# A change to a kernel

A Trainium2 kernel in raw Bass. Each change is traced through the code before it is run; then its result is given, and at the end why.

## The inputs

From the reference program:

~~~python
D_MODEL = 1024
BATCH = 1
SEQ = 1024
DEPTH = 1
HEAD_DIM = 64
BLOCK_Q = 128
NORM_EPS = 1e-6
NEG_INF = -1e30
ATTN_SCALE = HEAD_DIM ** -0.5
SWA_HEADS = 4
SWA_KV_HEADS = 2
SWA_GROUP = SWA_HEADS // SWA_KV_HEADS
SWA_WINDOW = 128
FOX_HEADS = 4
SB_HEADS = 4
DSA_HEADS = 4
IDX_HEADS = 4
IDX_DIM = 64
IDX_SCALE = IDX_DIM ** -0.5
DSA_TOPK_MAX = 256
T5_BUCKETS = 32
T5_MAX_DISTANCE = 128
T5_HEADS = SWA_HEADS + DSA_HEADS
N_BRANCHES = 4
BRANCH_WIDTH = 4 * HEAD_DIM
N_GROUPS = 4
EXPERTS_PER_GROUP = 8
N_EXPERTS = N_GROUPS * EXPERTS_PER_GROUP
EXPERT_FF = 512
TOP_K_IN_GROUP = 2
MOE_BLOCK = 128
IN_COLS = sum(IN_SPLITS)
kernel_name = 'hybrid_gated_swa_fox_stickbreak_dsa_hmoe'
_drawn_inputs = setup_inputs
def setup_inputs(seed: int = 0) -> dict:
    key = jax.random.key(seed)
    ks = jax.random.split(key, 17)
    f32 = jnp.float32
    nrm = lambda k, shp: jax.random.normal(k, shp, f32)
    return {
        'x': nrm(ks[0], (BATCH, SEQ, D_MODEL)),
        'norm_mix_g': 1.0 + 0.02 * nrm(ks[1], (DEPTH, D_MODEL)),
        'w_in': nrm(ks[2], (DEPTH, D_MODEL, IN_COLS)) * D_MODEL ** -0.5,
        'forget_bias': jax.random.uniform(ks[3], (DEPTH, FOX_HEADS), f32, 1.0, 5.0),
        'attn_sinks': 0.5 * nrm(ks[4], (DEPTH, SWA_HEADS)),
        'qk_gain': 1.0 + 0.02 * nrm(ks[5], (DEPTH, 3, 2, HEAD_DIM)),
        'w_branch': nrm(ks[6], (DEPTH, N_BRANCHES, BRANCH_WIDTH, D_MODEL)) * BRANCH_WIDTH ** -0.5,
        'w_out': nrm(ks[7], (DEPTH, D_MODEL, D_MODEL)) * D_MODEL ** -0.5,
        't5_table': 0.5 * nrm(ks[8], (T5_BUCKETS, T5_HEADS)),
        'norm_ffn_g': 1.0 + 0.02 * nrm(ks[9], (DEPTH, D_MODEL)),
        'w_router_group': nrm(ks[10], (DEPTH, D_MODEL, N_GROUPS)) * D_MODEL ** -0.5,
        'b_router_group': 0.01 * nrm(ks[11], (DEPTH, N_GROUPS)),
        'w_router_expert': nrm(ks[12], (DEPTH, D_MODEL, N_EXPERTS)) * D_MODEL ** -0.5,
        'b_router_expert': 0.01 * nrm(ks[13], (DEPTH, N_EXPERTS)),
        'w_expert_up': nrm(ks[14], (DEPTH, N_EXPERTS, D_MODEL, 2 * EXPERT_FF)) * D_MODEL ** -0.5,
        'w_expert_down': nrm(ks[15], (DEPTH, N_EXPERTS, EXPERT_FF, D_MODEL)) * EXPERT_FF ** -0.5,
    }
def setup_inputs(seed=0):
    import zlib
    import numpy as np
    out = dict(_drawn_inputs(seed))
    spreads = {}
    factors = {'attn_sinks': 200.0, 'qk_gain': 4.021, 'b_router_group': 10.437, 'b_router_expert': 3.004}
    for name, (base, spread) in spreads.items():
        noise = np.random.default_rng([zlib.crc32(name.encode()), seed]).standard_normal(out[name].shape)
        drawn = base * np.exp(spread * noise) if base else spread * noise
        out[name] = jnp.asarray(drawn.astype(out[name].dtype))
    for name, factor in factors.items():
        out[name] = (out[name] * factor).astype(out[name].dtype)
    return out
~~~

## The kernel

This version passes the check below. Parts that the changes do not touch are left out, as marked.

~~~python
from contextlib import ExitStack, contextmanager
import numpy as np
import concourse.bass as bass
from concourse import mybir
ALU = mybir.AluOpType
ACT = mybir.ActivationFunctionType
AX = mybir.AxisListType.X
F32 = mybir.dt.float32
FR = mybir.dt.float32r
BF16 = mybir.dt.bfloat16
I32 = mybir.dt.int32
U32 = mybir.dt.uint32
P = 128
D = 1024
T = 1024
KC = D // P
NT = T // P
HALF = 512
HD = 64
# ... lines 20 to 36 left out
GROUPS, PER_GROUP, EXPERTS, FF = 4, 8, 32, 512
# ... lines 38 to 42 left out
FOUND = 4
# ... lines 44 to 46 left out
    def sem(name):
        made.append(nc.alloc_semaphore(name))
        return made[-1]
# ... lines 50 to 58 left out
        last = pe.matmul(out, a_lo, b_hi, start=False, stop=(k == len(lhs) - 1))
# ... lines 60 to 80 left out
        sem = top.enter_context(semaphores(nc))
# ... lines 82 to 102 left out
        sb = lambda n, s, d=F32: c.enter_context(nc.sbuf_tensor(n, s, d))
# ... lines 104 to 118 left out
def project(nc, a, ident, hT, stream, selm, sel_at, qkh, qkl, vtok):
# ... lines 120 to 123 left out
    with ExitStack() as c:
        sb = lambda n, s, d=F32: c.enter_context(nc.sbuf_tensor(n, s, d))
        sem = c.enter_context(semaphores(nc))
# ... lines 127 to 158 left out
        consts = sem("pj_consts")
        x_act = sem("pj_x_act")
        x_scaled = sem("pj_x_scaled")
        x_turned = sem("pj_x_turned")
# ... lines 163 to 198 left out
        def _(sp):
# ... lines 200 to 246 left out
            for k in range(QK_CHUNKS):
# ... lines 248 to 250 left out
                if k == IDX_Q + 1:
                    sp.wait_ge(stored, 32 * (IDX_Q + 2))
                    sp.wait_ge(v_multiplied, 2 * NT)
                    for part, qk in enumerate((qkh, qkl)):
                        rows = slice(part * HD, (part + 1) * HD)
# ... lines 256 to 375 left out
        def _(dve):
# ... lines 377 to 412 left out
            def add(u):
# ... lines 414 to 419 left out
                else:
                    dve.wait_ge(added, u)
                    dve.scalar_tensor_tensor(acc, r[u % 2][:, 0:W], iw[:, i, h:h + 1], acc, ALU.mult,
                                             ALU.add).then_inc(added, 1)
            accs = [selm[:, sel_at[i]:sel_at[i] + i + 1, :].rearrange("p b k -> p (b k)") for i in PICK_PAIRS[0]]
            rounds = [0]
            def pick_round():
                if rounds[0] == 0:
                    dve.wait_ge(consts, 7)
                    dve.wait_ge(added, 2 * NH)
                    for i in PICK_PAIRS[0]:
                        diagonal = selm[:, sel_at[i] + i, :]
                        dve.tensor_tensor(diagonal, diagonal, later[:, :], ALU.add).then_inc(picked, 1)
# ... lines 433 to 464 left out
        def _(pe):
            pe.wait_ge(consts, 6)
            def turn_x(t):
# ... lines 468 to 472 left out
                last.then_inc(x_turned, 1)
# ... lines 474 to 515 left out
            def v_tile(n, halves, w, between={}):
                rows = slice(n % NT * P, (n % NT + 1) * P)
# ... lines 518 to 560 left out
def select_and_gate(nc, a, hT, stream, slots, selm, sel_at, qkh, qkl, gatesT, crow, t5line):
    with ExitStack() as c:
        sb = lambda n, s, d=F32: c.enter_context(nc.sbuf_tensor(n, s, d))
        sem = c.enter_context(semaphores(nc))
# ... lines 565 to 609 left out
        def _(sp):
# ... lines 611 to 625 left out
            sp.dma_start(slots.far[:, :], a["t5_table"][last:last + 1, NH:2 * NH].to_broadcast([P, NH])).then_inc(bias_loaded, 16)
            sp.dma_start(slots.sink[:, :], a["attn_sinks"][0:1, 0:NH].to_broadcast([P, NH])).then_inc(bias_loaded, 16)
# ... lines 628 to 640 left out
        def _(pool):
# ... lines 642 to 648 left out
            def low(k):
                pool.wait_ge(w_high, GATE_PIECE + k + 1)
                w2 = wh[side(k)][:, :, :].rearrange("p k n -> p (k n)")
                pool.tensor_tensor(wl[side(k)][:, :, :].rearrange("p k n -> p (k n)"), raw[place(k)][:, :],
                                   w2.bitcast(F32), ALU.subtract).then_inc(w_low, 1)
# ... lines 654 to 691 left out
        def _(act):
            act.wait_ge(f_dve, 1)
            act.activation(fa[:, :], fg[:, :], ACT.Abs, bias=fbias[:, 0:1]).then_inc(f_act, 1)
            act.wait_ge(f_act, 1)
            act.activation(fa[:, :], fa[:, :], ACT.Exp, scale=-1.0).then_inc(f_act, 1)
            act.wait_ge(f_act, 2)
            act.activation(fa[:, :], fa[:, :], ACT.Ln, bias=1.0).then_inc(f_act, 1)
            def high(k):
                act.wait_ge(w_loaded[place(k)], raw_count(k))
                act.wait_ge(gated, k * 2 - 2)
                act.activation(wh[side(k)][:, :, :], raw[place(k)][:, :].rearrange("p (k n) -> p k n", k=KC),
                               ACT.Copy).then_inc(w_high, 1)
# ... lines 704 to 716 left out
        def _(dve):
# ... lines 718 to 721 left out
            dve.tensor_tensor(fg[:, :], f32(fhl[:, 0, :]), f32(fhl[:, 1, :]), ALU.add).then_inc(f_dve, 1)
            dve.wait_ge(f_dve, 1)
            dve.tensor_scalar(fb[:, :], fg[:, :], fbias[:, 0:1], 0.0, ALU.add, ALU.min).then_inc(f_dve, 1)
# ... lines 725 to 729 left out
            dve.tensor_tensor(fb[:, :], fb[:, :], fa[:, :], ALU.subtract).then_inc(f_dve, 1)
            dve.wait_ge(f_dve, 3)
            dve.tensor_tensor_scan(fg[:, :], fb[:, :], fb[:, :], 0.0, ALU.add, ALU.min).then_inc(f_dve, 1)
# ... lines 733 to 735 left out
            dve.tensor_tensor(fhl[:, 1, :], fg[:, :], f32(fhl[:, 0, :]), ALU.subtract).then_inc(f_dve, 1)
# ... lines 737 to 741 left out
            for number, pair in enumerate(PICK_PAIRS):
                pick_rounds = TOPK // 8
                accs = [selm[:, sel_at[i]:sel_at[i] + i + 1, :].rearrange("p b k -> p (b k)") for i in pair]
                if number == 0:
                    pick_rounds -= EARLY_ROUNDS
                    dve.sem_inc(picked, 2)
                else:
                    for i in pair:
                        diagonal = selm[:, sel_at[i] + i, :]
                        dve.tensor_tensor(diagonal, diagonal, later[:, :], ALU.add).then_inc(picked, 1)
                n += 2
                with dve.Fori(0, pick_rounds) as rnd:
                    for j, acc in enumerate(accs):
                        dve.wait_ge(picked, rnd * 4 + n - 1 + j)
                        dve.sem_inc(wait_carrier, 1)
                        dve.max(top8[j][:, :], acc).then_inc(picked, 1)
                    for j, acc in enumerate(accs):
                        dve.wait_ge(picked, rnd * 4 + n + 1 + j)
                        dve.sem_inc(wait_carrier, 1)
# ... lines 761 to 766 left out
                if number == 1:
# ... lines 768 to 773 left out
                    for h in range(NH):
                        half = slice(h % 2 * BAND, (h % 2 + 1) * BAND)
                        dve.tensor_scalar(slots.t5[:, NH + h, :], tp[2 + h // 2][:, half], slots.far[:, h:h + 1], None,
                                          ALU.subtract).then_inc(tiles_made, 1)
# ... lines 778 to 782 left out
        def _(pe):
            pe.sem_inc(gated, 2)
# ... lines 785 to 809 left out
        self.sem, self.n = sem, 0
# ... lines 811 to 818 left out
PER_KIND = NH * NT
# ... lines 820 to 828 left out
class HeadSlots:
    def __init__(self, nc, c, sem):
        sb = lambda n, s, d=F32: c.enter_context(nc.sbuf_tensor(n, s, d, side="right"))
# ... lines 832 to 835 left out
        self.far = sb("at_far", [P, NH])
# ... lines 837 to 845 left out
    def add(self, nc, c, numbers):
# ... lines 847 to 857 left out
def load_head(sp, slots, H, qkh, qkl, crow):
# ... lines 859 to 863 left out
    for half in range(2):
        rows = slice(half * HD, (half + 1) * HD)
        sp.dma_start(slots.q[s][rows, :].bitcast(F32), q[half]).then_inc(slots.loaded[s], 16)
        sp.dma_start(slots.kh[s][rows, :].bitcast(F32), k[0]).then_inc(slots.loaded[s], 16)
        if kind != "fox":
            sp.dma_start(slots.kl[s][rows, :].bitcast(F32), k[1]).then_inc(slots.loaded[s], 16)
# ... lines 870 to 877 left out
def mix(nc, a, ident, lg, slots, selm, sel_at, oh_at, oh, ol, qkh, qkl, vtok, crow, gatesT, out, h2d, landed, ring):
# ... lines 879 to 902 left out
    with ExitStack() as c:
        sb = lambda n, s, d=F32: c.enter_context(nc.sbuf_tensor(n, s, d))
        sem = c.enter_context(semaphores(nc))
# ... lines 906 to 931 left out
        t_all = c.enter_context(nc.psum_tensor("at_tps", [P, 2, 4, P], F32))
        o_all = c.enter_context(nc.psum_tensor("at_ops", [P, 2, HALF], F32))
# ... lines 934 to 967 left out
        yp = [t_all[:, :, :, :].rearrange("p s b n -> p (s b n)"), o_all[:, :, :].rearrange("p s n -> p (s n)")]
# ... lines 969 to 996 left out
        scaled = sem("or_scaled")
# ... lines 998 to 1040 left out
        def _(sp):
# ... lines 1042 to 1095 left out
            sp.dma_start(br[:, :], a["b_router"].to_broadcast([P, 36])).then_inc(small_loaded, 16)
# ... lines 1097 to 1099 left out
            sp.dma_start(g[:, :], a["norm_ffn_g"].to_broadcast([P, D])).then_inc(small_loaded, 16)
# ... lines 1101 to 1111 left out
        def _(pool):
# ... lines 1113 to 1117 left out
            for n in o_group.values():
                after_group(pool, copied, n)
                hi, lo, raw = o_parts(n)
                pool.tensor_tensor(lo, raw, hi.bitcast(F32), ALU.subtract).then_inc(o_low, 1)
        @block.scalar
        def _(act):
            def soften(u):
# ... lines 1125 to 1128 left out
                act.activation(t[u % 2][:, 0:W], s_ps[u % 2][:, 0:W], ACT.Sigmoid, scale=-1.0).then_inc(soft, 1)
            def weigh(u):
                kind, W = kind_of(u), len(keys(u)) * P
                done = weighed[u // PER_KIND]
                nm = negmax[u % 4][:, 0:1]
                after(act, shaped, u)
                if kind == "dsa":
                    act.activation(x[u % 2][:, 0:W], x[u % 2][:, 0:W], ACT.Exp, bias=nm, scale=-1.0).then_inc(done, 1)
                    return
                after_keys(act, turned, u - 2)
                if kind == "fox":
                    act.activation(x[u % 2][:, 0:W], s_ps[u % 2][:, 0:W], ACT.Exp, bias=nm).then_inc(done, 1)
                else:
                    act.activation(t[u % 2][:, BAND - W:BAND + 1], x[u % 2][:, BAND - W:BAND + 1], ACT.Exp, bias=nm,
                                   scale=-1.0, accum_out=den[u % 4][:, :]).then_inc(done, 1)
            def copy_turned(g, u):
                _, b, n = groups[g]
                done = copied[groups[g][0] // PER_KIND]
                after_group(act, turned, g)
                if b is None:
                    hi, _, raw = o_parts(g)
                    act.activation(hi, flat(t_ps[g % 2]), ACT.Copy)
                    act.activation(raw, flat(t_ps[g % 2]), ACT.Copy).then_inc(done, 1)
# ... lines 1152 to 1154 left out
                act.activation(pT[u % 2][:, b:b + n, :], t_ps[g % 2][:, 0:n, :], ACT.Copy).then_inc(done, 1)
            def wb_hi(k):
# ... lines 1157 to 1159 left out
                act.activation(wb[k % 2].high[:, :], wb[k % 2].raw[:, :], ACT.Copy).then_inc(wb_high, 1)
            def wo_hi(k):
                act.wait_ge(wo_loaded[k], 16)
                act.activation(wo[k].high[:, :], wo[k].raw[:, :], ACT.Copy).then_inc(wo_high, 1)
# ... lines 1164 to 1193 left out
            def invert(tile, total, scale, bias):
                act.activation(ls[:, tile:tile + 1], total, ACT.Ln, scale=scale, bias=bias).then_inc(rooted, 1)
                act.wait_ge(rooted, tile + 1)
                act.activation(rs[:, tile:tile + 1], ls[:, tile:tile + 1], ACT.Exp, scale=-0.5).then_inc(inverted, 1)
            def copy(tile, k0, k1, n):
# ... lines 1199 to 1201 left out
                act.activation(hT[tile % 2][:, k0:k1, :], tp[:, k0 * P:k1 * P].rearrange("p (k n) -> p k n", n=P),
                               ACT.Copy).then_inc(hT_made, 1)
# ... lines 1204 to 1216 left out
        def _(dve):
# ... lines 1218 to 1220 left out
            def shape(u):
# ... lines 1222 to 1224 left out
                S, X = s_ps[u % 2], x[u % 2]
                peak = negmax[u % 4][:, :]
                done = shaped[u // PER_KIND]
                if kind == "fox":
                    after(dve, logits, u)
                    dve.tensor_reduce(peak, S[:, 0:W], AX, ALU.max, negate=True).then_inc(done, 1)
                    return
                if kind == "sb":
# ... lines 1233 to 1242 left out
                    dve.tensor_tensor(X[:, 0:W], keep[u % 2][:, T - W + 1:T + 1], keep[u % 2][:, T - W:T],
                                      ALU.subtract).then_inc(done, 1)
                    return
                after_keys(dve, turned, u - 2)
                if kind == "swa":
# ... lines 1248 to 1250 left out
                    bias_and_peak(X[:, BAND - W:BAND], S[:, 0:W], slots.t5[:, h, BAND - W:], slots.sink_neg[:, h:h + 1],
                                  peak).then_inc(done, 1)
# ... lines 1253 to 1255 left out
                if i < 2:
                    bias_and_peak(X[:, 0:W], S[:, 0:W], T5[:, BAND - W:], -PICKED, peak).then_inc(done, 1)
# ... lines 1258 to 1263 left out
                bias_and_peak(X[:, n0:W], X[:, n0:W], sel[:, n0:W], part[u % 2][:, 0:1], peak).then_inc(done, 1)
            def finish(u):
# ... lines 1266 to 1270 left out
                done = finished[u // PER_KIND]
# ... lines 1272 to 1274 left out
                if kind == "sb":
                    dve.tensor_copy(place, O[:, 0:HD]).then_inc(done, 1)
# ... lines 1277 to 1280 left out
                dve.tensor_scalar(place, O[:, 0:HD], rden[u % 2][:, 0:1], None, ALU.mult).then_inc(done, 1)
# ... lines 1282 to 1290 left out
            def parts(tile, k0=0, k1=KC):
# ... lines 1292 to 1299 left out
                dve.tensor_tensor(ml[s][:, k0:k1, :], here, mh[s][:, k0:k1, :].bitcast(F32), ALU.subtract).then_inc(m_low, 1)
# ... lines 1301 to 1311 left out
            for n in range(NP):
# ... lines 1313 to 1326 left out
                dve.tensor_tensor(total, total, tmp[m % 2], ALU.add).then_inc(added, 1)
# ... lines 1328 to 1340 left out
            dve.tensor_tensor(wr[:, :, :], wr[:, :, :], gcol[:, :].unsqueeze(2).to_broadcast([P, KC, P]), ALU.mult).then_inc(scaled, 1)
            def add_x(tile, cols, n):
# ... lines 1343 to 1350 left out
                dve.tensor_tensor(x2[s][:, cols], yp[s][:, cols], xt[s][:, cols], ALU.add).then_inc(x2_made, 1)
# ... lines 1352 to 1358 left out
            def log(tile):
                dve.wait_ge(routed, tile + 1)
                dve.scalar_tensor_tensor(lg[:, tile, :], lp[tile % 2][:, 0:36], rs[:, tile:tile + 1], br[:, :], ALU.mult,
                                         ALU.add).then_inc(logged, 1)
# ... lines 1363 to 1372 left out
            dve.tensor_scalar(ss[:, LAST:LAST + 1], ss[:, LAST:LAST + 1], 1.0 / D, EPS, ALU.mult, ALU.add).then_inc(half_mean, 1)
# ... lines 1374 to 1377 left out
        def _(pe):
# ... lines 1379 to 1478 left out
            def route(tile, k0, k1, n):
                s = tile % 2
                pe.wait_ge(hT_made, n)
                pe.wait_ge(scaled, 1)
# ... lines 1483 to 1539 left out
        sb = lambda n, s, d=F32: c.enter_context(nc.sbuf_tensor(n, s, d))
# ... lines 1541 to 1545 left out
IN_ROUTE = (2, 3, 4, 5)
# ... lines 1547 to 1551 left out
def split_high(act, ring, slot, r):
    act.activation(ring.wh[r][:, :, :], ring.raw[slot][:, :, :], ACT.Copy).then_inc(ring.w_high, 1)
def split_low(dve, ring, slot, r):
    dve.tensor_tensor(ring.wl[r][:, :, :], ring.raw[slot][:, :, :], ring.wh[r][:, :, :].bitcast(F32),
                      ALU.subtract).then_inc(ring.w_low, 1)
def route_and_experts(nc, a, ident, lg, eblk, pairs, slots, h2d, out, ring, landed):
    with ExitStack() as c:
        sb = lambda n, s, d=F32: c.enter_context(nc.sbuf_tensor(n, s, d))
        sem = c.enter_context(semaphores(nc))
# ... lines 1561 to 1564 left out
        gsc = sb("rt_gsc", [P, NT, GROUPS])
        goh = sb("rt_goh", [P, NT, GROUPS])
# ... lines 1567 to 1580 left out
        before = sb("rt_before", [P, P], BF16)
        steps = sb("rt_steps", [P, NT])
        count = sb("rt_count", [P, EXPERTS])
        nblk = sb("rt_nblk", [P, EXPERTS])
        bend = sb("rt_bend", [P, EXPERTS])
        base = sb("rt_base", [P, EXPERTS])
# ... lines 1587 to 1592 stand in the diff
        number = sb("rt_number", [P, NT, 2], BF16)
        bcol = sb("rt_bcol", [P, 1])
        stride = sb("rt_stride", [P, EXPERTS])
        own = sb("rt_own", [P, 1])
# ... lines 1597 to 1604 left out
        FC = FF // P
        wh, wl = ring.wh, ring.wl
        w_loaded, w_high, w_low, used = ring.w_loaded, ring.w_high, ring.w_low, ring.used
        ids_x = [sb(f"ex_ids_x{s}", [P, 2], I32) for s in range(2)]
        ids_o = [sb(f"ex_ids_o{s}", [P, 2], I32) for s in range(2)]
        xg = [sb(f"ex_xg{s}", [P, D]) for s in range(2)]
        xa = [sb(f"ex_xa{s}", [P, D]) for s in range(2)]
        xh = [sb(f"ex_xh{s}", [P, KC, P], FR) for s in range(2)]
        xl = [sb(f"ex_xl{s}", [P, KC, P], FR) for s in range(2)]
        gl = sb("ex_gl", [P, FF])
        act_ = sb("ex_act", [P, FF])
# ... lines 1616 to 1619 left out
        upp = c.enter_context(nc.psum_tensor("ex_upp", [P, FF], F32))
        ap_ = c.enter_context(nc.psum_tensor("ex_ap", [P, FC, P], F32))
        yp = c.enter_context(nc.psum_tensor("ex_yp", [P, D], F32))
        ids_ps = c.enter_context(nc.psum_tensor("rt_ids", [P, FOUND, 2], F32))
# ... lines 1624 to 1630 stand in the diff
        row = ap_[0:1, 0, :]
        consts = sem("rt_consts")
        zeroed = sem("rt_zeroed")
        d = sem("rt_d")
        e_done = sem("rt_e_done")
        summed_up = sem("rt_summed_up")
# ... lines 1637 to 1642 stand in the diff
        placed = sem("rt_placed")
        cleared = sem("ex_cleared")
        ids_x_loaded = [sem(f"ex_ids_x_loaded{s}") for s in range(2)]
        ids_o_loaded = [sem(f"ex_ids_o_loaded{s}") for s in range(2)]
        gathered = [sem(f"ex_gathered{s}") for s in range(2)]
        scattered = [sem(f"ex_scattered{s}") for s in range(2)]
        wait_carrier = sem("ex_wait_carrier")
        x_turned = sem("ex_x_turned")
# ... lines 1651 to 1653 left out
        silu_done = sem("ex_silu_done")
        act_made = sem("ex_act_made")
        a_turned = sem("ex_a_turned")
        a_high = sem("ex_a_high")
# ... lines 1658 to 1664 stand in the diff
        position = lambda b, j: (b + 1) * PAIRS + j
        place = lambda s, j: ((s + 1) % 2 * PAIRS + j) % RAW
        SKIPPED = UP_PAIRS
        CONSTS = 16
        marks = {}
        @block.sync
        def _(sp):
# ... lines 1672 to 1675 left out
            sp.wait_ge(planned, 1)
            sp.wait_ge(gathered[0], 16)
            n = trips(sp)
            expert = lambda b: sp.value_load(eblk[0:1, bass.ds(b, 1)], min_val=0, max_val=EXPERTS - 1)
            def step(b, s):
                e = expert(b + 1)
                for j in range(PAIRS):
                    if j == UP_PAIRS:
                        e = expert(b)
                    sp.wait_ge(w_low, position(b, j) - RAW + 1)
                    load_pair(sp, a, ring, place(s, j), e, j)
# ... lines 1687 to 1694 left out
        def _(dve):
            dve.sem_inc(scaled, 1)
            dve.sem_inc(ring.w_low, FIRST)
            done = [0]
            def step(ins):
                done[0] += 1
                ins.then_inc(d, 1)
                dve.wait_ge(d, done[0])
# ... lines 1703 to 1717 left out
            dve.wait_ge(consts, 2)
# ... lines 1719 to 1734 left out
            dve.wait_ge(consts, CONSTS)
            dve.wait_ge(summed_up, 1)
            S = [P, EXPERTS, NT]
            step(dve.tensor_reduce(count[:, :].unsqueeze(2), sums.rearrange("p t e -> p e t"), AX, ALU.add))
            step(dve.tensor_tensor(cmp, count[:, :].unsqueeze(2).to_broadcast(S),
                                   steps[:, :].unsqueeze(1).to_broadcast(S), ALU.is_gt))
            step(dve.tensor_reduce(nblk[:, :].unsqueeze(2), cmp, AX, ALU.add))
            step(dve.tensor_tensor_scan(bend[:, :], nblk[:, :], nblk[:, :], 0.0, ALU.add, ALU.max))
            step(dve.tensor_tensor(base[:, :], bend[:, :], nblk[:, :], ALU.subtract))
            step(dve.scalar_tensor_tensor(base[:, :], base[:, :], float(P), to_end[:, :], ALU.mult, ALU.add))
            dve.wait_ge(ranked, 1)
            E = [P, NT, EXPERTS]
            step(dve.scalar_tensor_tensor(slot, ranks, P - 0.5, base[:, :].unsqueeze(1).to_broadcast(E), ALU.is_ge, ALU.mult))
            step(dve.tensor_tensor(slot, slot, ranks, ALU.add))
# ... lines 1749 to 1762 stand in the diff
                dve.wait_ge(ids_ready, b)
                find(b, shifted)
            find(0, posf)
            step(dve.scalar_tensor_tensor(bcmp[:, :], bend[:, :], bcol[:, 0:1], stride[:, :], ALU.is_le, ALU.mult))
            step(dve.tensor_reduce(ebcol[:, :], bcmp[:, :], AX, ALU.add))
            step(dve.tensor_tensor(ebcol[:, :], ebcol[:, :], own[:, :], ALU.add))
            marks["ebcol"] = done[0]
            number_tokens(0)
            step(dve.tensor_tensor(halfc[:, :], bend[0:1, EXPERTS - 1:EXPERTS].to_broadcast([1, MAX_BLOCKS // 2]),
                                   evens[:, :], ALU.is_gt))
            step(dve.tensor_reduce(half[:, :], halfc[:, :], AX, ALU.add))
            step(dve.tensor_scalar(pairs[:, :], half[:, :], -1.0, None, ALU.add))
            dve.wait_ge(row_made, 1)
            dve.tensor_copy(eblk[:, :], row[:, 0:MAX_BLOCKS + 2]).then_inc(planned, 1)
            find_next(1)
            step(dve.tensor_copy(pos[:, :, :], posf[:, :, :]))
            dve.wait_ge(e_done, 2)
            step(dve.tensor_reduce(gsum[:, :, :], gsc[:, :, :], AX, ALU.add))
            step(dve.reciprocal(pg[:, :, :], gsum[:, :, :]))
            step(dve.tensor_scalar(rsum[:, :, :], rinv[:, :, :], 1.0, None, ALU.add))
            step(dve.reciprocal(rsum[:, :, :], rsum[:, :, :]))
            number_tokens(1)
# ... lines 1785 to 1790 stand in the diff
            def low(b, s, j, skipped=0):
                dve.wait_ge(w_high, position(b, j) + 1 - skipped)
                split_low(dve, ring, place(s, j), place(s, j) % RING)
            def x_lo(b, s):
                dve.wait_ge(x_high, b + 1)
                dve.tensor_tensor(xl[s][:, :, :], xp[:, :, :], xh[s][:, :, :].bitcast(F32), ALU.subtract).then_inc(x_low, 1)
            def gate_up(b, last_up):
                dve.wait_ge(silu_done, b + 1)
                dve.wait_ge(used, last_up)
                dve.tensor_tensor(act_[:, :], upp[:, :], gl[:, :], ALU.mult).then_inc(act_made, 1)
            def a_lo(b, high=ah, low=al):
# ... lines 1802 to 1814 stand in the diff
            number_tokens(3)
            low(0, 0, 1)
            low(0, 0, 2)
            dve.wait_ge(planned, 1)
            n = trips(dve)
            with dve.Fori(0, n) as it:
                for s in range(2):
                    b = it * 2 + s
# ... lines 1823 to 1840 left out
        def _(pool):
            def const(ins):
                ins.then_inc(consts, 1)
# ... lines 1844 to 1861 left out
            const(pool.iota(number[:, :, 0], pattern=[[0, NT]], base=-P, channel_multiplier=1, **F))
            const(pool.iota(number[:, :, 1], pattern=[[P, NT]], base=P - T, channel_multiplier=0, **F))
            const(pool.iota(spot[:, :], pattern=[[1, P]], base=0, channel_multiplier=0, **F))
            const(pool.iota(bcol[:, :], pattern=[[0, 1]], base=-EXPERTS, channel_multiplier=1, **F))
            const(pool.iota(evens[:, :], pattern=[[2, MAX_BLOCKS // 2]], base=-EXPERTS, channel_multiplier=0, **F))
            for q in range(2):
                const(pool.iota(entry[:, q, :, 0], pattern=[[P, NT]], base=0, channel_multiplier=1))
            pool.dma_start(slots.rearrange("(p n) a -> p n a", p=P), empty[:, :, :]).then_inc(emptied, 16)
            pool.sem_inc(ring.w_loaded[0], 16)
# ... lines 1871 to 1877 stand in the diff
            def gather(s, loads):
                pool.wait_ge(ids_x_loaded[s], loads)
# ... lines 1880 to 1890 stand in the diff
                                        bass.IndirectOffsetOnAxis(ap=found[:, b:b + 1], axis=0), **rows).then_inc(gathered[b % 2], 16)
            def note(q, tiles):
                for t in tiles:
                    pool.indirect_dma_start(slots[:, :], bass.IndirectOffsetOnAxis(ap=pos[:, q, t:t + 1], axis=0),
                                            entry[:, q, t, :], None).then_inc(placed, 16)
# ... lines 1896 to 1901 left out
            pool.wait_ge(consts, CONSTS)
            pool.wait_ge(emptied, 16)
            pool.wait_ge(d, marks["entry"])
            note(0, range(0, 4))
            pool.wait_ge(x_turned, 1)
            gather_found(2)
            note(0, range(4, NT))
            pool.wait_ge(x_turned, 2)
# ... lines 1910 to 1944 stand in the diff
                pool.sem_inc(wait_carrier, 1)
            pool.wait_ge(ids_x_loaded[0], n * 16 + 16)
            pool.sem_inc(wait_carrier, 1)
        @block.scalar
        def _(act):
            act.sem_inc(ring.w_high, FIRST)
# ... lines 1951 to 1954 left out
            act.wait_ge(d, marks["group"])
            act.activation(gsc[:, :, :], gs[:, :, :], ACT.Exp).then_inc(e_done, 1)
            for p in IN_ROUTE[:3]:
                high_in_route(p)
# ... lines 1959 to 1964 stand in the diff
                act.wait_ge(used, position(b, j) - RING + 1)
                split_high(act, ring, place(s, j), place(s, j) % RING)
            def loads(it, s):
                return it * 16 + 16 + 16 * s
            def x_hi(b, s):
                act.wait_ge(x_turned, b + 1)
                act.activation(xh[s][:, :, :], xp[:, :, :], ACT.Copy).then_inc(x_high, 1)
            def silu(b):
                act.wait_ge(g_made, b + 1)
                act.activation(gl[:, :], gp[:, :], ACT.Silu).then_inc(silu_done, 1)
            def a_hi(b, high=ah):
# ... lines 1976 to 1986 stand in the diff
            high(0, 0, 1, 16)
# ... lines 1988 to 1994 stand in the diff
                    a_hi(b)
                    high(b, s, 4, loads(it, s))
                    high(b, s, 5, loads(it, s))
                    x_hi(b + 2, s)
                    high(b + 1, 1 - s, 0, loads(it + s, 1 - s))
                    silu(b + 1)
# ... lines 2001 to 2006 stand in the diff
            high(n * 2, 0, 5, loads(n, 0))
            def last_high(j):
                act.wait_ge(w_loaded[place(1, j)], loads(n, 1))
                act.wait_ge(used, position(n * 2, j - 1))
                split_high(act, ring, place(1, j), place(1, j) % RING)
            last_high(UP_PAIRS)
            silu(n * 2 + 1)
# ... lines 2014 to 2021 stand in the diff
                                      scale=ids_o[1][:, 1:2].bitcast(F32))
            last.then_inc(scaled, 1)
        @block.tensor
        def _(pe):
            pe.sem_inc(ring.used, FIRST)
            flat = lambda ap: ap.rearrange("p t e -> p (t e)")
            pe.wait_ge(consts, CONSTS)
            pe.wait_ge(d, marks["full"])
# ... lines 2030 to 2034 left out
            for t in range(NT - 1):
                for k in range(2):
                    earlier = full[:, k, t:t + 1, :].to_broadcast([P, NT - 1 - t, EXPERTS])
                    last = pe.matmul(ranks[:, t + 1:, :], ones[:, :], earlier, start=False,
# ... lines 2039 to 2057 stand in the diff
                for _ in range(n):
                    pe.matmul(gp[:, :], ones[:, :], full[:, :, :, :].rearrange("p k t e -> p (k t e)"), start=True, stop=True)
            def turn_x(b, s, gathers):
                pe.wait_ge(gathered[s], gathers)
                if not isinstance(b, int) or b > 0:
# ... lines 2063 to 2065 left out
                last.then_inc(x_turned, 1)
# ... lines 2067 to 2079 left out
            def up(b, s, first, r0, between=None):
# ... lines 2081 to 2083 left out
                for j in range(UP_PAIRS):
                    pe.wait_ge(w_low, first + j + 1)
                    products((r0 + j) % RING, (gp[:, :], upp[:, :]), (xh[s], xl[s]), j * PAIR, j, j == UP_PAIRS - 1, g_made)
                    if between is not None:
                        between(j)
            def down(b, s, between=None):
                pe.wait_ge(a_low, b + 1)
                pe.wait_ge(scaled, b + 1)
                for j in range(UP_PAIRS, PAIRS):
                    pe.wait_ge(w_low, position(b, j) + 1)
                    products(place(s, j) % RING, (yp[:, 0:HALF], yp[:, HALF:D]), (ah, al), (j - UP_PAIRS) * PAIR, j, j == PAIRS - 1)
                    if between is not None:
                        between(j)
            def turn_a(b):
                pe.wait_ge(act_made, b + 1)
# ... lines 2099 to 2109 stand in the diff
            with pe.Fori(0, n) as it:
                for s in range(2):
                    b = it * 2 + s
                    up(b + 1, 1 - s, position(b, 0), place(s, 0), lambda j: turn_x(b + 2, s, it * 16 + 32) if j == 1 else None)
# ... lines 2114 to 2119 left out
            for h, bank in enumerate((gp[:, :], upp[:, :])):
                cols = slice(h * HALF, (h + 1) * HALF)
# ... lines 2122 to 2129 left out
def lay_out(inputs):
    offs = np.cumsum([0, 256, 128, 128, 256, 256, 256, 4, 256, 256, 256, 256, 64, 64, 256, 64, 4, 4096])
    (a_q, a_k, a_v, f_q, f_k, f_v, f_g, s_q, s_k, s_v, d_q, d_k, d_v, i_q, i_k, i_w, gates) = offs[:-1]
    w = np.asarray(inputs["w_in"])[0]
    rows = lambda m: np.ascontiguousarray(m.reshape(-1, P, m.shape[-1]).transpose(1, 0, 2))
# ... lines 2135 to 2187 left out
~~~

## The check

Each version is built for the chip and then run in the instruction-level simulator with its race detector on. The run must end, and the outputs must be finite and agree with the reference within bounds. A version can fail by a data race, a semaphore race, a deadlock, NaN or inf, wrong values, a read of memory that it has not written, or a refusal by the build. The simulator fills memory that was never written with NaN and refuses most reads of bytes that still belong to an earlier tile.

## Change 1, to the kernel above

~~~diff
--- before.py
+++ after.py
@@ -1587,6 +1587,8 @@
         posf = sb("rt_posf", [P, 2, NT])
         shifted = sb("rt_shifted", [P, 2, NT])
         found = sb("rt_found", [P, FOUND], I32)
+        gate_part = sb("rt_gate_part", [P, 2, NT, 3], BF16)
+        gate_found = sb("rt_gate_found", [P, 2])
         pos = sb("rt_pos", [P, 2, NT], I32)
         entry = sb("rt_entry", [P, 2, NT, 2], I32)
         spot = sb("rt_spot", [P, P], BF16)
@@ -1624,7 +1626,13 @@
         prod = xa[1][:, 0:2 * NT * EXPERTS].rearrange("p (k t e) -> p k t e", k=2, t=NT)
         by_group = xa[1][:, 512:768].rearrange("p (t q j) -> p t q j", t=NT, q=GROUPS)
         slot = xa[1][:, 768:1024].rearrange("p (t e) -> p t e", t=NT)
-        at_spot = [xa[0][:, k * HALF:(k + 1) * HALF].bitcast(BF16).rearrange("p (t s) -> p t s", t=NT) for k in range(2)]
+        spots = lambda ap: ap.bitcast(BF16).rearrange("p (t s) -> p t s", t=NT)
+        of_tile = lambda tile: [spots(tile[:, k * HALF:(k + 1) * HALF]) for k in range(2)]
+        at_spot = {0: of_tile(xa[0]), 1: of_tile(xa[1]), 2: [spots(gl[:, :]), spots(act_[:, :])], 3: of_tile(xa[1])}
+        ids_at = {0: ids_ps[:, 0, :], 1: ids_ps[:, 1, :], 2: upp[:, 0:2], 3: ids_ps[:, 3, :]}
+        far = {b: gsc[:, (b - 2) * 4:(b - 2) * 4 + 4, :].rearrange("p t g -> p (t g)")[:, 0:2 * NT].rearrange("p (k t) -> p k t", k=2) for b in (2, 3)}
+        gate_rest = shifted
+        gates_at = ap_[:, 1, 0:6].rearrange("p (b n) -> p b n", b=2)
         cmp = xa[1][:, 512:768].rearrange("p (e t) -> p e t", e=EXPERTS)
         ranks = yp[:, 0:NT * EXPERTS].rearrange("p (t e) -> p t e", t=NT)
         sums = yp[:, HALF:HALF + NT * EXPERTS].rearrange("p (t e) -> p t e", t=NT)
@@ -1637,6 +1645,10 @@
         ranked = sem("rt_ranked")
         ids_summed = sem("rt_ids_summed")
         ids_ready = sem("rt_ids_ready")
+        measured = sem("rt_measured")
+        spotted = sem("rt_spotted")
+        gates_summed = sem("rt_gates_summed")
+        gates_ready = sem("rt_gates_ready")
         row_made = sem("rt_row_made")
         planned = sem("rt_planned")
         emptied = sem("rt_emptied")
@@ -1658,7 +1670,6 @@
         a_low = sem("ex_a_low")
         scaled = sem("ex_scaled")
         last_made = sem("ex_last_made")
-        nobody = sem("ex_nobody")
         block = c.enter_context(nc.Block())
         sv = slots.rearrange("(b p) a -> b p a", p=P)
         trips = lambda eng: eng.value_load(pairs[0:1, 0:1], min_val=EXPERTS // 2 - 1, max_val=MAX_BLOCKS // 2 - 1)
@@ -1749,14 +1760,17 @@
             step(dve.tensor_tensor(slot, slot, first[:, :].unsqueeze(1).to_broadcast(E), ALU.add))
             step(dve.tensor_tensor(prod, full[:, :, :, :], slot.unsqueeze(1).to_broadcast([P, 2, NT, EXPERTS]), ALU.mult))
             step(dve.tensor_reduce(posf[:, :, :].unsqueeze(3), prod, AX, ALU.add))
+            for b in (2, 3):
+                step(dve.tensor_scalar(far[b], posf[:, :, :], -float(b * P), None, ALU.add))
+            marks["far"] = done[0]
             def find(b, positions):
                 for k in range(2):
-                    step(dve.tensor_tensor(at_spot[k], spot[:, :].unsqueeze(1).to_broadcast([P, NT, P]),
+                    step(dve.tensor_tensor(at_spot[b][k], spot[:, :].unsqueeze(1).to_broadcast([P, NT, P]),
                                            positions[:, k, :].unsqueeze(2).to_broadcast([P, NT, P]), ALU.is_equal))
                     marks["at_spot", b, k] = done[0]
             def number_tokens(b):
                 dve.wait_ge(ids_summed, b + 1)
-                dve.tensor_scalar(found[:, b:b + 1], ids_ps[:, b, 0:1], ids_ps[:, b, 1:2], float(T), ALU.add,
+                dve.tensor_scalar(found[:, b:b + 1], ids_at[b][:, 0:1], ids_at[b][:, 1:2], float(T), ALU.add,
                                   ALU.add).then_inc(ids_ready, 1)
             def find_next(b):
                 step(dve.tensor_scalar(shifted[:, :, :], posf[:, :, :], -float(b * P), None, ALU.add))
@@ -1785,6 +1799,14 @@
             step(dve.tensor_tensor(gate[0], pg[:, :, :], rsum[:, :, :], ALU.mult))
             step(dve.tensor_tensor(gate[1], gate[0], rinv[:, :, :], ALU.mult))
             marks["entry"] = done[0]
+            gates = entry[:, :, :, 1].bitcast(F32)
+            for m in range(3):
+                step(dve.tensor_copy(gate_part[:, :, :, m], gates if m == 0 else gate_rest[:, :, :]))
+                if m < 2:
+                    step(dve.tensor_tensor(gate_rest[:, :, :], gates if m == 0 else gate_rest[:, :, :],
+                                           gate_part[:, :, :, m], ALU.subtract))
+            marks["gates"] = done[0]
+            number_tokens(2)
             def low_in_route(p):
                 dve.wait_ge(ring.w_high, p + 1)
                 split_low(dve, ring, p, p % RING)
@@ -1802,13 +1824,11 @@
                 dve.wait_ge(a_high, b + 1)
                 dve.tensor_tensor(low[:, 0:FC, :], ap_[:, :, :], high[:, 0:FC, :].bitcast(F32), ALU.subtract).then_inc(a_low, 1)
             low_in_route(IN_ROUTE[0])
-            low_in_route(IN_ROUTE[1])
             x_lo(0, 0)
-            low_in_route(IN_ROUTE[2])
-            find_next(2)
-            low_in_route(IN_ROUTE[3])
-            number_tokens(2)
-            find_next(3)
+            for p in IN_ROUTE[1:]:
+                low_in_route(p)
+            dve.wait_ge(gates_summed, 2)
+            dve.tensor_reduce(gate_found[:, :].unsqueeze(2), gates_at, AX, ALU.add).then_inc(gates_ready, 1)
             x_lo(1, 1)
             low(0, 0, 0)
             gate_up(0, position(0, 0))
@@ -1871,7 +1891,6 @@
             pool.sem_inc(ring.w_loaded[1], 16)
             for tile in xg:
                 pool.memset(tile[:, :], 0.0).then_inc(cleared, 1)
-            pool.memset(ids_o[1][:, :], T).then_inc(nobody, 1)
             rows = dict(bounds_check=T - 1, oob_is_err=False)
             def load_ids(tile, b, loaded):
                 pool.dma_start(tile[:, :], sv[bass.ds(b, 1)].rearrange("a p n -> p (a n)")).then_inc(loaded, 16)
@@ -1880,11 +1899,11 @@
                 pool.sem_inc(wait_carrier, 1)
                 pool.indirect_dma_start(xg[s][:, :], None, h2d[:, :],
                                         bass.IndirectOffsetOnAxis(ap=ids_x[s][:, 0:1], axis=0), **rows).then_inc(gathered[s], 16)
-            def scatter(b, s):
+            def scatter(b, s, ids=None):
                 pool.wait_ge(scaled, b + 2)
                 pool.sem_inc(wait_carrier, 1)
-                pool.indirect_dma_start(out[:, :], bass.IndirectOffsetOnAxis(ap=ids_o[s][:, 0:1], axis=0),
-                                        xa[s][:, :], None, compute_op=ALU.add, **rows).then_inc(scattered[s], 16)
+                pool.indirect_dma_start(out[:, :], bass.IndirectOffsetOnAxis(
+                    ap=ids_o[s][:, 0:1] if ids is None else ids, axis=0), xa[s][:, :], None, compute_op=ALU.add, **rows).then_inc(scattered[s], 16)
             def gather_found(b):
                 pool.wait_ge(ids_ready, b + 1)
                 pool.indirect_dma_start(xg[b % 2][:, :], None, h2d[:, :],
@@ -1910,35 +1929,37 @@
             gather_found(3)
             note(1, range(NT))
             pool.wait_ge(placed, 16 * 2 * NT)
-            load_ids(ids_o[0], 0, ids_o_loaded[0])
             load_ids(ids_x[0], 4, ids_x_loaded[0])
-            pool.wait_ge(nobody, 1)
-            for s in range(2):
-                pool.indirect_dma_start(out[:, :], bass.IndirectOffsetOnAxis(ap=ids_o[1][:, 0:1], axis=0),
-                                        xa[s][:, :], None, **rows).then_inc(scattered[s], 16)
+            def rows_ahead(b, s, it):
+                pool.wait_ge(x_turned, b + 3)
+                pool.sem_inc(wait_carrier, 1)
+                gather(s, it * 16 + 16)
+                pool.wait_ge(gathered[1 - s], it * 16 + 32 + 16 * s)
+                pool.sem_inc(wait_carrier, 1)
+                load_ids(ids_x[1 - s], b + 5, ids_x_loaded[1 - s])
+            def next_list(b, s, it):
+                pool.wait_ge(scattered[1 - s], it * 16 + 16 * s)
+                pool.sem_inc(wait_carrier, 1)
+                load_ids(ids_o[1 - s], b + 1, ids_o_loaded[1 - s])
+            rows_ahead(0, 0, 0)
+            scatter(0, 0, found[:, 0:1])
+            rows_ahead(1, 1, 0)
+            next_list(1, 1, 0)
+            scatter(1, 1, found[:, 1:2])
             pool.wait_ge(planned, 1)
             n = trips(pool)
-            def next_list(b, s, it):
-                pool.wait_ge(scattered[1 - s], it * 16 + 16 + 16 * s)
-                pool.sem_inc(wait_carrier, 1)
-                load_ids(ids_o[1 - s], b + 1, ids_o_loaded[1 - s])
-            with pool.Fori(0, n) as it:
+            with pool.Fori(1, n) as it:
                 for s in range(2):
                     b = it * 2 + s
-                    pool.wait_ge(x_turned, b + 3)
-                    pool.sem_inc(wait_carrier, 1)
-                    gather(s, it * 16 + 16)
-                    pool.wait_ge(gathered[1 - s], it * 16 + 32 + 16 * s)
-                    pool.sem_inc(wait_carrier, 1)
-                    load_ids(ids_x[1 - s], b + 5, ids_x_loaded[1 - s])
+                    rows_ahead(b, s, it)
                     next_list(b, s, it)
                     scatter(b, s)
             next_list(n * 2, 0, n)
             scatter(n * 2, 0)
-            pool.wait_ge(scattered[0], n * 16 + 32)
+            pool.wait_ge(scattered[0], n * 16 + 16)
             pool.sem_inc(wait_carrier, 1)
             scatter(n * 2 + 1, 1)
-            pool.wait_ge(scattered[1], n * 16 + 32)
+            pool.wait_ge(scattered[1], n * 16 + 16)
             pool.sem_inc(wait_carrier, 1)
             for s in range(2):
                 pool.wait_ge(gathered[s], n * 16 + 32)
@@ -1959,6 +1980,18 @@
             act.wait_ge(d, marks["ratio"])
             act.activation(rinv[:, :, :], ratio[:, :, :], ACT.Exp).then_inc(e_done, 1)
             high_in_route(IN_ROUTE[3])
+            def find(b):
+                for k in range(2):
+                    for t in range(NT):
+                        act.activation(at_spot[b][k][:, t, :], spot[:, :], ACT.Abs, scale=-1.0,
+                                       bias=far[b][:, k, t:t + 1]).then_inc(measured, 1)
+                for k in range(2):
+                    act.wait_ge(measured, (b - 2) * 2 * NT + (k + 1) * NT)
+                    last = act.activation(at_spot[b][k], at_spot[b][k], ACT.Relu, scale=-1.0, bias=1.0)
+                last.then_inc(spotted, 1)
+            act.wait_ge(consts, CONSTS)
+            act.wait_ge(d, marks["far"])
+            find(2)
             act.preload_act_table_set("silu_and_others")
             def high(b, s, j, loads):
                 act.wait_ge(w_loaded[place(s, j)], loads)
@@ -1976,11 +2009,19 @@
                 act.wait_ge(a_turned, b + 1)
                 act.activation(high[:, 0:FC, :], ap_[:, :, :], ACT.Copy).then_inc(a_high, 1)
             def scale(b, s, it, last_down):
-                act.wait_ge(ids_o_loaded[s], it * 16 + 16)
-                act.wait_ge(scattered[s], it * 16 + 16)
+                if isinstance(it, int):
+                    act.wait_ge(gates_ready, 1)
+                    act.wait_ge(ids_summed, FOUND)
+                    gates = gate_found[:, s:s + 1]
+                else:
+                    act.wait_ge(ids_o_loaded[s], it * 16)
+                    act.wait_ge(scattered[s], it * 16)
+                    gates = ids_o[s][:, 1:2].bitcast(F32)
                 act.wait_ge(used, last_down)
-                act.activation(xa[s][:, :], yp[:, :], ACT.Copy, scale=ids_o[s][:, 1:2].bitcast(F32)).then_inc(scaled, 1)
+                act.activation(xa[s][:, :], yp[:, :], ACT.Copy, scale=gates).then_inc(scaled, 1)
             x_hi(0, 0)
+            act.wait_ge(gates_summed, 2)
+            find(3)
             x_hi(1, 1)
             high(0, 0, 0, 16)
             silu(0)
@@ -1988,7 +2029,7 @@
             high(0, 0, 2, 16)
             act.wait_ge(planned, 1)
             n = trips(act)
-            with act.Fori(0, n) as it:
+            def trip(it):
                 for s in range(2):
                     b = it * 2 + s
                     high(b, s, 3, loads(it, s))
@@ -2001,6 +2042,9 @@
                     high(b + 1, 1 - s, 1, loads(it + s, 1 - s))
                     high(b + 1, 1 - s, 2, loads(it + s, 1 - s))
                     scale(b, s, it, position(b, PAIRS))
+            trip(0)
+            with act.Fori(1, n) as it:
+                trip(it)
             high(n * 2, 0, 3, loads(n, 0))
             a_hi(n * 2)
             high(n * 2, 0, 4, loads(n, 0))
@@ -2014,8 +2058,8 @@
             last_high(UP_PAIRS + 1)
             a_hi(n * 2 + 1, xh[0])
             scale(n * 2, 0, n, position(n * 2, PAIRS))
-            act.wait_ge(ids_o_loaded[1], n * 16 + 16)
-            act.wait_ge(scattered[1], n * 16 + 16)
+            act.wait_ge(ids_o_loaded[1], n * 16)
+            act.wait_ge(scattered[1], n * 16)
             for h, bank in enumerate((gp, upp)):
                 act.wait_ge(last_made, h + 1)
                 last = act.activation(xa[1][:, h * HALF:(h + 1) * HALF], bank[:, :], ACT.Copy,
@@ -2039,19 +2083,28 @@
                                      stop=(t == NT - 2 and k == 1), skip_group_check=True)
             last.then_inc(ranked, 1)
             def sum_ids(b):
+                if b >= 2:
+                    pe.wait_ge(spotted, b - 1)
+                if b == 3:
+                    pe.wait_ge(ids_ready, 3)
                 for k in range(2):
-                    pe.wait_ge(d, marks["at_spot", b, k])
+                    if b < 2:
+                        pe.wait_ge(d, marks["at_spot", b, k])
                     for t in range(NT):
-                        last = pe.matmul(ids_ps[:, b, :], at_spot[k][:, t, :], number[:, t, :],
+                        last = pe.matmul(ids_at[b], at_spot[b][k][:, t, :], number[:, t, :],
                                          start=(k == 0 and t == 0), stop=(k == 1 and t == NT - 1))
                 last.then_inc(ids_summed, 1)
+            def sum_gates(b):
+                for k in range(2):
+                    for t in range(NT):
+                        last = pe.matmul(gates_at[:, b, :], at_spot[b][k][:, t, :], gate_part[:, k, t, :],
+                                         start=(k == 0 and t == 0), stop=(k == 1 and t == NT - 1))
+                last.then_inc(gates_summed, 1)
             sum_ids(0)
             pe.wait_ge(d, marks["ebcol"])
             pe.matmul(row, ebcol[:, :], ident[:, :], start=True, stop=True).then_inc(row_made, 1)
             sum_ids(1)
             def between(j):
-                if j == 0:
-                    sum_ids(2)
                 if j == 1:
                     turn_x(1, 1, 16)
             def keep_busy(n):
@@ -2099,11 +2152,18 @@
                 for k in range(FC):
                     last = pe.transpose(ap_[:, k, :], act_[:, k * P:(k + 1) * P], ident[:, :])
                 last.then_inc(a_turned, 1)
+            sum_ids(2)
             keep_busy(6)
+            pe.wait_ge(planned, 1)
+            pe.wait_ge(d, marks["gates"])
+            for b in range(2):
+                sum_gates(b)
             turn_x(0, 0, 16)
             keep_busy(5)
+            pe.wait_ge(ids_ready, 3)
             up(0, 0, FIRST, FIRST, between)
             sum_ids(3)
+            pe.wait_ge(gates_ready, 1)
             turn_a(0)
             pe.wait_ge(planned, 1)
             n = trips(pe)
~~~

### Trace

1. Hunks in order.
   - New SBUF `gate_part` (bf16 [P,2,8,3]) and `gate_found` ([P,2]).
   - New views: `at_spot` per block (`xa[0]`, `xa[1]`, `gl`/`act_`, `xa[1]`), `ids_at` (block 2 in `upp[:, 0:2]`), `far` for blocks 2 and 3 inside `gsc`, `gate_rest = shifted`, `gates_at` in `ap_`.
   - Semaphores `measured`, `spotted`, `gates_summed`, `gates_ready` come and `nobody` goes.
   - DVE: writes `far`, splits the gates, reorders the low parts, reduces `gates_at`.
   - Pool: drops the dummy scatters, peels trip 0, scatters blocks 0 and 1 with `found`.
   - ACT: `find(2)`, `find(3)`, peeled trip, thresholds lower by 16.
   - PE: `sum_ids(2)` moved, `sum_gates` added, extra waits.

2. `ap_` bank. `row = ap_[0:1, 0, :]` and `gates_at = ap_[:, 1, 0:6]` share the 2 KiB bank. Can `sum_gates` collide with DVE's copy of `row`? PE waits `planned` 1, which that copy raises. Block 1's `start=True` clears bits over the bank while block 0's sums lie there. The Trainium skill's PSUM page says only bits are cleared, not data, and block 0's group is already finished. DVE reads after `gates_summed` 2; `turn_a(0)` waits `gates_ready` 1. Closed in both directions.

3. `upp` and `ids_ps`. `sum_ids(2)` writes `upp[:, 0:2]`; DVE reads it after `ids_summed` 3 and raises `ids_ready` to 3; PE waits `ids_ready` 3 before `up(0, ...)`. Block 3 also waits `ids_ready` 3, so DVE's reads of `ids_ps` for blocks 0 and 1 are over. These accesses are ordered.

4. `at_spot` storage. Each view is 512 fp32, which is 1024 bf16, or 8 x 128. Block 2 lies in `gl` and `act_`; `silu(0)` waits `g_made` 1, after `sum_ids(2)` in PE's program order. `find(3)` overwrites `xa[1]` only after `gates_summed` 2. The first `scale` waits `ids_summed` 4, so `sum_ids(3)` has read it. Abs results are guarded by `measured`: for block 2, 8 then 16; for block 3, 24 then 32. `spotted` reaches 1 and 2, which PE awaits as `b - 1`.

5. `far` in `gsc`. `gsc` is [P,8,4], 32 floats. `far[2]` takes floats 0 to 15 and `far[3]` floats 16 to 31, so the whole tile is covered. Is `gsc` dead when `far` is written? Its writer is ACT: `act.activation(gsc[:, :, :], gs[:, :, :], ACT.Exp).then_inc(e_done, 1)`, behind `marks["group"]`. Its reader is DVE: `dve.wait_ge(e_done, 2)` followed by `step(dve.tensor_reduce(gsum[:, :, :], gsc[:, :, :], AX, ALU.add))`. That reader stands after `find(0, posf)`, `find_next(1)` and the copy to `pos`. The new `far` writes stand right after the reduction into `posf`, well before it. The tile is therefore still live.

6. Consequence for values. `gsum` then sums four entries of `posf - 256` or `posf - 384` instead of four exponentials. `pg` is its reciprocal, and `gate[0]` and `gate[1]` are multiplied from it. Every gate is wrong, both through the list entries and through `gate_part`. If ACT's exponential came late instead, `find` would read exponentials as positions.

7. Ordering of the two writers. Which wait puts ACT's exponential before DVE's `far`? Between them DVE waits on `consts` (raised by Pool), `summed_up` and `ranked` (raised by PE), and on its own `d`. The printed PE waits before those sums are `consts` and `marks["full"]`, neither raised by ACT. The first printed DVE wait on ACT here is `e_done` 2, after the `far` writes. `marks["group"]` orders DVE before ACT only. Part of DVE's preparation is left out; the printed lines give no edge from the exponential to `far`. The engines have separate instruction streams and synchronise only through semaphores, as the architecture page of the Trainium skill states. This is a write-write race on the 32 floats of `gsc`.

8. Gate split. `gates` views the odd words of `entry` as fp32; each `gate_part[..., m]` is a bf16 rounding and `gate_rest` the remainder, three parts in all. `shifted` was last read by `find(1, ...)`, earlier on DVE under `step`. Matmul operands are bf16 [128,128] and [128,3] into fp32 PSUM, which is legal. The DVE reduction takes one PSUM input.

9. Pool loop. `scatter(0, 0, found)` waits `scaled` 2: one from DVE's initial increment, one from block 0's scale. `next_list(1, 1, 0)` waits `scattered[0]` 16 and loads `ids_o[0]` for block 2. ACT at trip 1 waits `ids_o_loaded[0]` 16 and `scattered[0]` 16. At trip 1, s=0, Pool waits `scattered[1]` 16 and loads `ids_o[1]` for block 3. In a middle trip such as 5, s=0, block 10's list is load 5, giving 80 = `it * 16`. At the end, block 2n's list is load n of `ids_o[0]`, and Pool's final waits are n*16+16 on each side, matching n+1 scatters. Removing the dummy scatters agrees with the lowered thresholds.

10. Progress. PE's `sum_ids(2)` needs ACT's `find(2)`, which needs `marks["far"]` and route weights already requested. `number_tokens(2)` follows. `x_lo(0, 0)` needs `turn_x(0, ...)`, which follows `sum_gates`, which needs `marks["gates"]`, reached before it on DVE. DVE's `gates_summed` wait comes after that. No cycle appears.

11. Weighing. The reuse of live `gsc` is the fault. Its corruption would give wrong gates even if a hidden wait ordered ACT before DVE. On the printed lines nothing orders the ACT exponential and the DVE `far` writes, and that unordered pair is met before the output is complete. The forecast is a data race, with wrong values as the alternative if an unseen line orders the two.

Verdict before the run: it fails with a data race (chance of passing: 5 in 100).

### Result

The version failed with a data race.

~~~text
RaceCondition: Single-core race (core 0)
WRITE(rt_gsc) without proper synchronization with prior op WRITE(rt_gsc) which is Activation instruction #658, but this WRITE is only synchronized with Activation instructions through #657.
Prior Instruction I-11804 : ACT Activation wait:S[rt_d]>=2 out=[dt.float32@rt_gsc_set:[[32, 128], [1, 32]]] in=[dt.float32@rt_gs_set:[[32, 128], [1, 32]], 0, 1, 0] func=ActivationFunctionType.Exp  update:S[rt_e_done]++1
Current Instruction I-11312 : DVE TensorScalarPtr wait:S[rt_d]>=33 out=[dt.float32@rt_gsc_set:[[32, 128], [1, 16]]] in=[dt.float32@rt_posf_set:[[16, 128], [1, 16]], -256] op0=AluOpType.add reverse0=False op1=AluOpType.bypass reverse1=False apply_transpose=False is_tensor_scalar_addr=False is_scalar_tensor_tensor=False is_tensor_tensor_scan=False negate_second_output=False  update:S[rt_d]++1
~~~

## Trying a fix

Steps 5 and 7 found this fault: ACT's `Exp` into `rt_gsc`, and DVE's 16-float `far` write with operand -256, that is block 2. The write stands ahead of `e_done` 2 and the `gsum` reduction. A repair must place both writes behind that last printed reader.

~~~diff
--- before.py
+++ after.py
@@ -1761,7 +1761,4 @@
             step(dve.tensor_tensor(prod, full[:, :, :, :], slot.unsqueeze(1).to_broadcast([P, 2, NT, EXPERTS]), ALU.mult))
             step(dve.tensor_reduce(posf[:, :, :].unsqueeze(3), prod, AX, ALU.add))
-            for b in (2, 3):
-                step(dve.tensor_scalar(far[b], posf[:, :, :], -float(b * P), None, ALU.add))
-            marks["far"] = done[0]
             def find(b, positions):
                 for k in range(2):
@@ -1793,4 +1790,7 @@
             dve.wait_ge(e_done, 2)
             step(dve.tensor_reduce(gsum[:, :, :], gsc[:, :, :], AX, ALU.add))
+            for b in (2, 3):
+                step(dve.tensor_scalar(far[b], posf[:, :, :], -float(b * P), None, ALU.add))
+            marks["far"] = done[0]
             step(dve.reciprocal(pg[:, :, :], gsum[:, :, :]))
             step(dve.tensor_scalar(rsum[:, :, :], rinv[:, :, :], 1.0, None, ALU.add))
~~~

`e_done` 2 counts both ACT exponentials, and `step` finishes the `gsum` reduction before `far` overwrites `gsc`. `posf` is still intact there. ACT raises `e_done` 2 before `find(2)` waits for `marks["far"]`, so the later mark closes no cycle, and it is still recorded before the ACT block is built. No space is added. The remaining risk is an unseen reader of `gsc`, or a second fault in the peeled trips or the shared storage. Chance of passing: 84 in 100.

The patched version passed the check.

The patch passed, so the check finds no second fault behind the race; the patched version was not run on a chip. It cures the fault: both `far` writes follow the `e_done` 2 wait and the `gsum` read. What it gives up is that ACT's `find(2)` can no longer start before that DVE read. No space is added and no wait is dropped. The order was not the only possible repair, as the "must" before the patch suggests: a tile of its own for `far`, at the price of 32 floats per partition, would also end the sharing; that was not run.

## Why change 1 failed

The rule comes from the architecture page of the Trainium skill: engines run in parallel and order only through semaphores. DVE's own count in `rt_d` says nothing of ACT's exponential. Before the change the printed DVE code met `gsc` only behind `dve.wait_ge(e_done, 2)`, and that wait protected it.

A chip would be harmed by the code's own dataflow. With the exponential first, `gsum` sums positions; with `far` first, ACT's `find`, after the exponential in its own stream, reads exponentials. Neither outcome was run.

The trace in hindsight. The forecast was right, by the true cause: steps 5 and 7 decided it together, and both hold.

Recounted: `far` covers 2 x 16 = 32 floats, `measured` runs 8, 16, 24, 32, block 10's list is load 5 (80), and side 0 gets n + 1 scatters.

Step 7 rested partly on left-out DVE and PE lines; the message settles that no wait there orders the pair. Step 10's "route weights already requested" also rests on left-out lines; the patched version's pass shows that it meets no deadlock in the simulator, and the check reports no fault in the ordering of steps 2 to 4 or the counts of step 9. The wrong gates of step 6 were not run.

To carry over. When new scratch is carved out of an existing tile, list that tile's writers and readers on every engine, and check that waits order every read and write of the old contents, on whichever engine, before the new write, or that the scratch is itself done with before the tile's own first write.
